# A change to a kernel

A Trainium2 kernel in raw Bass. Each change is traced through the code before it is run; then its result is given, and at the end why.

## The inputs

From the reference program:

~~~python
D_MODEL = 1024
BATCH = 1
SEQ = 256
DEPTH = 1
ML_HEADS = 4
ML_HEAD_DIM = 256
ML_W = ML_HEADS * ML_HEAD_DIM
ML_CHUNK = 64
SC_W = D_MODEL
CONV_K = 3
SB_HEADS = 16
SB_HEAD_DIM = 64
SB_W = SB_HEADS * SB_HEAD_DIM
SB_BLOCK = 128
N_BRANCH = 3
D_FF = 4 * D_MODEL
EPS = 1e-6
SPLIT_SIZES = (ML_W, ML_W, ML_W, ML_W, ML_HEADS, ML_HEADS,
               SC_W, SC_W, SC_W,
               SB_W, SB_W, SB_W,
               D_MODEL, D_MODEL, D_MODEL)
N_IN = sum(SPLIT_SIZES)
LRU_WIDTH = D_MODEL // 4
LRU_BLOCKS = 4
LRU_BLOCK_W = LRU_WIDTH // LRU_BLOCKS
LRU_CONV = 4
LRU_C = 8.0
GLA_HEADS = 4
GLA_DV = (D_MODEL // 4) // GLA_HEADS
GLA_DK = GLA_DV // 2
GLA_GATE_RANK = 16
GLA_TAU = 16.0
GLA_CHUNK = 64
MOBA_HEADS = 8
MOBA_DH = (D_MODEL // 2) // MOBA_HEADS
MOBA_BLOCK = 256
MOBA_TOPK = 3
MOBA_Q_CHUNK = 128
REL_BUCKETS = 32
REL_MAX_DIST = 128
D_FF_2 = -(-8 * D_MODEL // (3 * 256)) * 256
GLA_QK_W = GLA_HEADS * GLA_DK
GLA_V_W = GLA_HEADS * GLA_DV
RMS_EPS = 1e-6
def setup_inputs(seed=0):
    out = dict(first_inputs(seed))
    for name, value in second_inputs(seed + 1).items():
        if name != "x":
            out[name + "_2"] = value
    return out
def setup_inputs(seed=0):
    import zlib
    import numpy as np
    out = dict(_drawn_inputs(seed))
    spreads = {}
    factors = {'ml_norm_g': 4.042,
     'post_mix_norm_2': 3.472,
     'pre_ffn_norm_2': 3.398,
     'post_ffn_norm_2': 17.692,
     'lru_conv_b_2': 2.773,
     'lru_ba_2': 64.0,
     'lru_bx_2': 58.444,
     'gla_gate_b_2': 8.0,
     'gla_norm_2': 5.184,
     'rel_bias_2': 2.998}
    for name, (base, spread) in spreads.items():
        noise = np.random.default_rng([zlib.crc32(name.encode()), seed]).standard_normal(out[name].shape)
        drawn = base * np.exp(spread * noise) if base else spread * noise
        out[name] = __import__('jax').numpy.asarray(drawn.astype(out[name].dtype))
    for name, factor in factors.items():
        out[name] = (out[name] * factor).astype(out[name].dtype)
    return out
~~~

## The kernel

This version passes the check below. Parts that the changes do not touch are left out, as marked.

~~~python
from contextlib import ExitStack
import concourse.bass as bass
import concourse.mybir as mybir
F32 = mybir.dt.float32
F32R = mybir.dt.float32r
ALU = mybir.AluOpType
ACT = mybir.ActivationFunctionType
AX = mybir.AxisListType
P = 128
T = 256
TT = T // P
D = 1024
KD = D // P
NG = 512
# ... lines 15 to 17 left out
ML_H, ML_D = 4, 256
# ... lines 19 to 44 left out
K_ID, K_TRI, K_ONES, K_END = 0, P, 2 * P, 3 * P
# ... lines 46 to 90 left out
GROUPS = plan_groups()
# ... lines 92 to 95 left out
FIRST_U, LAST_U = {}, {}
for _u, (_n, _k, _m) in enumerate(UNITS):
    FIRST_U.setdefault(GROUPS[_n][0], _u)
    LAST_U[GROUPS[_n][0]] = _u
NU = len(UNITS)
# ... lines 101 to 107 stand in the diff
    return sum(eng in readers(GROUPS[m][0]) for m in range(n + 1))
TURNS = [("x", KD, "norm_mix_g"), ("ysb", KD, None), ("yml", KD, "ml_norm_g"), ("merged", KD, None),
         ("h2", KD, "norm_mlp_g"), ("h3", KD, "pre_mix_norm_2"), ("gla", 2, "gla_norm_2"),
# ... lines 111 to 118 left out
U_IF = 1
TURN_SB = ML0 + 6
TURN_ML = TURN_SB + 2
B2 = FIRST_U["lru"]
# ... lines 123 to 125 left out
def build(nc, dram, out):
    ctx = ExitStack()
    def sb(name, shape, dt=F32, stack=None):
        return (stack or ctx).enter_context(nc.sbuf_tensor(name, shape, dt))
    def sem(name):
        return ctx.enter_context(nc.semaphore(name))
# ... lines 132 to 134 left out
    xT_hi = sb("xT_hi", [P, KD, T], F32R)
    xT_lo = sb("xT_lo", [P, KD, T], F32R)
    x_tok = sb("x_tok", [P, TT, D])
    tok = sb("tok", [P, TT, D])
# ... lines 139 to 145 left out
    rstd = sb("rstd", [P, 7, TT])
# ... lines 147 to 150 left out
    ident = con[:, K_ID:K_ID + P]
    negtri = con[:, K_TRI:K_TRI + P]
    negones = con[:, K_ONES:K_ONES + P]
    mix, area = ExitStack(), ExitStack()
# ... lines 155 to 170 left out
    mlo = sb("mlo", [P, TT, D], stack=mix)
# ... lines 172 to 174 left out
    i_row = sb("i_row", [ML_H, T], stack=area)
    f_row = sb("f_row", [ML_H, T], stack=area)
    e_row = sb("e_row", [ML_H, T], stack=area)
    one_row = sb("one_row", [ML_H, T], stack=area)
    negm_row = sb("negm_row", [ML_H, T], stack=area)
    bm_row = sb("bm_row", [ML_H, T], stack=area)
    hot = sb("hot", [BUCKETS + 1, 2 * T], stack=area)
# ... lines 182 to 196 stand in the diff
    ml_sq = sb("ml_sq", [P, TT, ML_H], stack=mix)
    ml_ms = sb("ml_ms", [P, TT, ML_H], stack=mix)
    ml_rstd = sb("ml_rstd", [P, TT, ML_H], stack=mix)
    mix.close()
# ... lines 201 to 203 left out
    relu = sb("relu", [P, 2, 2 * NG], stack=ffn)
# ... lines 205 to 216 left out
    mixed = sb("mixed", [P, TT, D], stack=area)
# ... lines 218 to 227 left out
    GD = GLA_H * GLA_DV
# ... lines 229 to 246 left out
    acc = ctx.enter_context(nc.psum_tensor("acc", [P, 2, 2, NG], F32))
    M = [ctx.enter_context(nc.psum_tensor(f"m{i}", [P, NG], F32)) for i in range(4)]
    landed = [sem(f"landed{i}") for i in range(LANDS)]
    x_in = [sem(f"x_in{t}") for t in range(TT)]
    rows_in, con_in, small_in, gain_in, late_in = (
        sem(n) for n in ("rows_in", "con_in", "small_in", "gain_in", "late_in"))
    tab_out, copies_out, bias_in, stored = (sem(n) for n in ("tab_out", "copies_out", "bias_in", "stored"))
    half_hi, half_lo = sem("half_hi"), sem("half_lo")
    hi_ready, lo_ready, units_done = sem("hi_ready"), sem("lo_ready"), sem("units_done")
    read_act, read_dve = sem("read_act"), sem("read_dve")
# ... lines 257 to 271 stand in the diff
    sig_o = sem("sig_o")
    ml_s, ml_w, ml_wm, ml_p, ml_num, ml_y, ml_ss, ml_rs, yml_ready = (
# ... lines 274 to 280 stand in the diff
        sem(n) for n in ("g_sets", "glr_turned", "glr_ready", "g_gate", "g_ln", "g_min", "g_cum", "g_exp",
                         "g_qk", "g_at", "g_atc", "g_atm"))
    kl_turned, kl_ready, g_kv, g_state, g_o, g_osq, g_oss, g_rs, g_y, g_sig = (
        sem(n) for n in ("kl_turned", "kl_ready", "g_kv", "g_state", "g_o", "g_osq", "g_oss", "g_rs", "g_y",
                         "g_sig"))
    l_conv, l_gates, l_sig, l_exp, l_m2, l_mult, l_y, l_hi, l_lo, l_gin, l_gel, l_lam, l_sp, l_spn = (
        sem(n) for n in ("l_conv", "l_gates", "l_sig", "l_exp", "l_m2", "l_mult", "l_y", "l_hi", "l_lo",
                         "l_gin", "l_gel", "l_lam", "l_sp", "l_spn"))
    gate2_ready, sig2_ready, act2_ready = sem("gate2_ready"), sem("sig2_ready"), sem("act2_ready")
    act2_hi, act2_lo = sem("act2_hi"), sem("act2_lo")
# ... lines 291 to 297 left out
    def _(sp):
        for t in range(TT):
            sp.dma_start(x_tok[:, t, :], dram["x"][t * P:(t + 1) * P, :]).then_inc(x_in[t], 16)
        sp.dma_start(con[:], dram["con"]).then_inc(con_in, 16)
        sp.dma_start(rows[0:V_ROWS, :], dram["vectors"]).then_inc(rows_in, 16)
        def load(u):
            n, k, m = UNITS[u]
            _, weight, segs, *_ = GROUPS[n]
            if u >= LANDS:
                sp.wait_ge(lo_ready, u - LANDS + 1)
# ... lines 308 to 314 left out
        for u in range(NU):
            load(u)
# ... lines 317 to 323 stand in the diff
            if u == 5:
                sp.wait_ge(tab_ready, 1)
                sp.dma_start(by_distance.rearrange("a (h j) -> (a h) j", h=MB_H), tab[:]).then_inc(tab_out, 16)
            if u == SB0:
                sp.wait_ge(tab_out, 16)
                sp.dma_start(by_query, by_distance.to_broadcast([P, MB_H * 2 * T])).then_inc(copies_out, 16)
            if u == FIRST_U["up1"]:
                sp.wait_ge(turn_lo, TURN_AT["merged"] + 4)
# ... lines 332 to 338 stand in the diff
                        sp.dma_start(wab[:, i, c, :], dram[name][2 * c:2 * c + 2].rearrange("b i j -> (b i) j")
                                     ).then_inc(late_in, 16)
            if u == B2 + 5:
                sp.dma_start(gain_b[:], dram["post_mix_norm_2"].to_broadcast([P, D])).then_inc(gain_in, 16)
            if u == B2 + 9:
                sp.wait_ge(copies_out, 16)
# ... lines 345 to 350 left out
            if u == FIRST_U["dn0"]:
                sp.wait_ge(gained, 4)
                sp.dma_start(gain_b[:], dram["post_ffn_norm_2"].to_broadcast([P, D])).then_inc(gain_in, 16)
        for j in range(2):
            for t in range(TT):
                sp.wait_ge(x_half, 4 + 2 * j + t + 1)
                sp.dma_start(out[t * P:(t + 1) * P, j * NG:(j + 1) * NG], x_tok[:, t, j * NG:(j + 1) * NG]
                             ).then_inc(stored, 16)
        sp.wait_ge(stored, 32 * TT)
    LATE = 16 * (1 + 2 * LC)
    @block.tensor
    def _(pe):
        mm = nc.tensor.matmul
# ... lines 364 to 396 left out
        def product(u, between):
            n, k0, m = UNITS[u]
            name, _, _, kk, act, form = GROUPS[n]
            xh, xl = lhs_of(act)
            w, s = width(n), u % PARTS
            if k0 == 0 and n >= 2:
# ... lines 403 to 408 stand in the diff
            for k in range(m):
                if k == (m // 2 if u == 0 else 0):
                    pe.wait_ge(hi_ready, u + 1)
                    pe.wait_ge(lo_ready, u + 1)
                first, end = k0 + k == 0, k0 + k == kk - 1
# ... lines 414 to 417 left out
                if form == "tok":
                    for t in range(TT):
                        to = acc[:, n % 2, t, 0:w]
                        ts = slice(t * P, (t + 1) * P)
# ... lines 422 to 424 left out
                else:
                    for c in range(w // P):
                        to = acc[:, n % 2, c // 2, (c % 2) * T:(c % 2 + 1) * T]
# ... lines 428 to 454 left out
        def sb_scores(h):
            if h == 0:
                pe.wait_ge(read_dve, reads_before(G_AT["sbv1"], "dve"))
# ... lines 458 to 465 left out
        def sb_remain(h):
# ... lines 467 to 470 left out
            mm(z[:, P:T], negones, w[:, T:T + P], start=False, stop=True,
               skip_group_check=True).then_inc(sb_r, 1)
        def sb_values(h):
            pe.wait_ge(sb_am, h + 1)
# ... lines 475 to 481 stand in the diff
            v = slice(h * SB_D, (h + 1) * SB_D)
            mm(o[:, 0:SB_D], a[:, 0:P], sbv[:, 0, v], start=True, stop=True)
            mm(o[:, SB_D:2 * SB_D], a[:, P:T], sbv[:, 0, v], start=True, stop=False)
            mm(o[:, SB_D:2 * SB_D], a[:, T:T + P], sbv[:, 1, v], start=False, stop=True).then_inc(sb_av, 1)
# ... lines 486 to 505 stand in the diff
                for t in range(TT):
                    at = (i * TT + t) * ML_H
                    last = nc.tensor.transpose(M[2][:, at:at + ML_H], row[:, t * P:(t + 1) * P],
                                               ident[0:ML_H, 0:ML_H])
            last.then_inc(cols_turned, 1)
        def ml_scores(h):
            s, b = M[2 * (h % 2)], M[2 * (h % 2) + 1]
            if h < 2:
                pe.wait_ge(sb_a, SB_H)
                pe.wait_ge(sb_y, SB_H)
                pe.wait_ge(read_dve, reads_before(G_AT["mlv1"], "dve"))
# ... lines 517 to 523 left out
            mm(b[:, 0:T], sel[:, h * P:(h + 1) * P], negm_row[:, :], start=True, stop=True).then_inc(ml_s, 1)
# ... lines 525 to 575 left out
        def gla_scores():
            pe.wait_ge(g_qk, 3)
            for t in range(TT):
                ts = slice(t * P, (t + 1) * P)
# ... lines 580 to 595 left out
        def gla_values():
            pe.wait_ge(g_state, 1)
            pe.wait_ge(g_atm, 1)
            for t in range(TT):
                to = M[3][:, t * GD:(t + 1) * GD]
# ... lines 601 to 610 left out
        def lru_gates():
            pe.wait_ge(l_conv, 1)
            pe.wait_ge(late_in, LATE)
            pe.wait_ge(row_ready, 2)
            for i in range(2):
                for c in range(LC):
                    for b in range(2):
                        bs = slice(64 * b, 64 * b + 64)
                        last = mm(M[2 * i + b][bs, c * T:(c + 1) * T], wab[bs, i, c, :], lw[bs, 0, c, :],
                                  start=True, stop=True)
            last.then_inc(l_gates, 1)
# ... lines 622 to 635 left out
        def between(u, k):
            if (u, k) == (LAST_U["psc1"], 2):
                pe.wait_ge(read_dve, reads_before(G_AT["psc0"], "dve"))
                turn("merged", tok, half=0)
            if (u, k) == (FIRST_U["out0"], 2):
                pe.wait_ge(read_dve, reads_before(G_AT["psc1"], "dve"))
                turn("merged", tok, half=1)
            if (u, k) == (LAST_U["out1"], 2):
                pe.wait_ge(read_dve, reads_before(G_AT["out0"], "dve"))
                turn("h2", x_tok, half=0)
            if (u, k) == (FIRST_U["up0"], 2):
                pe.wait_ge(read_dve, reads_before(G_AT["out1"], "dve"))
# ... lines 648 to 650 left out
            if (u, k) == (LAST_U["down1"], 2):
                pe.wait_ge(xg_ready, 1)
                pe.wait_ge(row_ready, 1)
                turn("h3", tok, half=0)
# ... lines 655 to 668 stand in the diff
            if (u, k) == (B2 + 10, 2):
                gla_additions()
            if (u, k) == (B2 + 11, 2):
# ... lines 672 to 684 left out
        for u in range(NU):
# ... lines 686 to 691 left out
            if u == 0:
                pe.wait_ge(small_in, 80)
                pe.wait_ge(pool_set, 1)
                pe.wait_ge(turn_hi, KD // 2)
                pe.wait_ge(turn_lo, KD // 2)
# ... lines 697 to 704 stand in the diff
            if 1 <= i <= SB_H:
                sb_remain(i - 1)
# ... lines 707 to 715 left out
            if u == TURN_SB:
                pe.wait_ge(sb_y, SB_H)
                pe.wait_ge(ml_y, ML_H)
                turn("ysb", tok)
            if u == TURN_ML:
                pe.wait_ge(yml_ready, 1)
                turn("yml", mlo)
            if u == B2 + 3:
                lru_gates()
            if u == B2 + 4:
                gla_gate()
            if u == B2 + 9:
                gla_keys()
            between(u, UNITS[u][2])
    @block.scalar
    def _(act):
        steps = [0]
        squares_done = [0]
        activate = nc.scalar.activation
        def link(ins):
            steps[0] += 1
            ins.then_inc(act_step, 1)
            act.wait_ge(act_step, steps[0])
        def split(u):
# ... lines 740 to 746 left out
            activate(whi[:, u % PARTS, 0:m, 0:w], land[:, u % LANDS, 0:m, 0:w], ACT.Copy).then_inc(hi_ready, 1)
        def square(j, src, junk, halves):
            for t in range(TT):
                cols = slice(halves[0] * NG, (halves[-1] + 1) * NG)
                ins = activate(junk, src[:, t, cols], ACT.Square, scale=D ** -0.5,
                               accum_out=squares[:, j, halves[0], t:t + 1])
                if t < TT - 1:
                    link(ins)
            squares_done[0] += 1
            ins.then_inc(sq_act, 1)
            act.wait_ge(sq_act, squares_done[0])
        def scale(j, src, count):
            act.wait_ge(rstd_ready, j + 1)
            activate(tok[:, 0, :], src[:, 0, :], ACT.Copy, scale=rstd[:, j, 0:1]).then_inc(norm_act, 1)
        def turn_split(stage, hi, k_to=0, bank=0, half=None):
            _, kk, gain = [s for s in TURNS if s[0] == stage][0]
            for b in range(kk // 2) if half is None else (2 * half, 2 * half + 1):
# ... lines 764 to 767 left out
                else:
                    for i in range(2):
                        g = V_AT[gain] + 2 * b + i
                        last = activate(hi[:, k_to + 2 * b + i, :], M[bank + b][:, i * T:(i + 1) * T], ACT.Copy,
                                        scale=vecs[:, g:g + 1])
# ... lines 773 to 882 left out
        activate(whi[:, 0, 0:UK // 2, :], land[:, 0, 0:UK // 2, :], ACT.Copy).then_inc(half_hi, 1)
        turn_split("x", xT_hi, half=0)
        activate(whi[:, 0, UK // 2:, :], land[:, 0, UK // 2:, :], ACT.Copy).then_inc(hi_ready, 1)
        turn_split("x", xT_hi, half=1)
        split(1)
        for u in range(NU):
            n = UNITS[u][0]
            name = GROUPS[n][0]
            ends = u == LAST_U[name]
            if u == MB_TURN1[0] + 1:
                turn_split("moba1", y2T_hi, LC + 4, 1)
            if u == FIRST_U["out0"]:
# ... lines 895 to 902 stand in the diff
                square(5, x_tok, tok[:, 0, 0:NG], (0,))
                act.wait_ge(x_half, 4)
                turn_split("h4", xT_hi, half=1)
                square(5, x_tok, tok[:, 0, 0:NG], (1,))
            if u != LAST_U["mix1"]:
                split(u + 2)
# ... lines 909 to 915 stand in the diff
                turn_split("merged", ysbT_hi, half=0)
            if u == LAST_U["out1"]:
                act.wait_ge(read_dve, reads_before(G_AT["out0"], "dve"))
                square(1, x_tok, tok[:, 0, 0:NG], (0,))
                turn_split("h2", xT_hi, half=0)
            if u == LAST_U["down0"] + 1:
                act.wait_ge(xg_ready, 1)
# ... lines 923 to 926 left out
            if u == U_IF + 2:
                act.wait_ge(rows_ready, 1)
                link(activate(e_row[:, :], f_row[:, :], ACT.Abs))
                link(activate(e_row[:, :], e_row[:, :], ACT.Exp, scale=-1.0))
                activate(e_row[:, :], e_row[:, :], ACT.Ln, bias=1.0).then_inc(e_ready, 1)
            if u == U_IF + 6:
                act.wait_ge(cols_turned, 1)
                act.wait_ge(c_ready, 1)
                activate(floor_col[:].rearrange("p t h -> p (t h)"), M[2][:, TT * ML_H:2 * TT * ML_H], ACT.Exp,
                         scale=-1.0).then_inc(floor_ready, 1)
# ... lines 937 to 946 left out
            if ends and name[:3] == "mlo":
                j = int(name[3])
                product_done(name)
                activate(mlo[:, :, j * NG:(j + 1) * NG], acc[:, n % 2], ACT.Exp, scale=-1.0).then_inc(read_act, 1)
            if ends and name[:3] in ("gsb", "gml", "gsc"):
                product_done(name)
                if name != "gsb0":
                    act.wait_ge(read_dve, reads_before(n - 1, "dve"))
                activate(gate[:], acc[:, n % 2], ACT.Sigmoid).then_inc(read_act, 1)
# ... lines 956 to 958 left out
                turn_split("yml", ymlT_hi)
            if ends and name[:3] == "scb":
# ... lines 961 to 969 stand in the diff
                if j >= 2:
                    act.wait_ge(a_lo, j - 1)
                activate(relu2[:, j % 2, :], relu[:, j % 2, :], ACT.Square).then_inc(act_step, 1)
                steps[0] += 1
# ... lines 974 to 983 stand in the diff
                lru_sigmoids()
                lru_decays()
            if u == B2 + 5:
                gla_logs()
            if u == B2 + 6:
                gla_exps()
            if u == B2 + 7:
                lru_root()
            if u == B2 + 9:
                gla_copies()
            if u == B2 + 10:
                act.wait_ge(read_dve, reads_before(G_AT["gout"], "dve"))
                activate(gsig[:], gout[:], ACT.Sigmoid).then_inc(g_sig, 1)
            if u == B2 + 11:
# ... lines 998 to 1004 left out
            if ends and name == "mv":
                product_done(name)
                for t in range(TT):
                    last = activate(mbv[:, t, :], acc[:, n % 2, t, :], ACT.Copy, scale=factor3[:, t:t + 1])
                last.then_inc(read_act, 1)
            if ends and name[:3] == "mix" or ends and name[:2] == "dn":
# ... lines 1011 to 1022 stand in the diff
                j = int(name[2:])
                act.wait_ge(gate2_ready, j + 1)
                activate(sig2[:, j % 2, :], act2[:, j % 2, :], ACT.Sigmoid).then_inc(sig2_ready, 1)
                act.wait_ge(act2_ready, j + 1)
                activate(a2T_hi[:, 2 * j:2 * j + 2, :].rearrange("p a b -> p (a b)"), act2[:, j % 2, :],
                         ACT.Copy).then_inc(act2_hi, 1)
    @block.vector
    def _(dve):
        v = nc.vector
        steps = [0]
        def link(ins):
            steps[0] += 1
            ins.then_inc(dve_step, 1)
            dve.wait_ge(dve_step, steps[0])
        def split(u):
# ... lines 1038 to 1043 left out
            v.tensor_tensor(wlo[:, u % PARTS, 0:m, 0:w], land[:, u % LANDS, 0:m, 0:w],
                            whi[:, u % PARTS, 0:m, 0:w].bitcast(F32), ALU.subtract).then_inc(lo_ready, 1)
        def scale(j, src):
# ... lines 1047 to 1062 left out
        def turn_split(stage, hi, lo, k_to=0, bank=0, half=None):
# ... lines 1064 to 1156 left out
        def gla_scaled():
            dve.wait_ge(g_exp, 4)
            dve.wait_ge(read_dve, reads_before(G_AT["gqk"], "dve"))
            v.scalar_tensor_tensor(out=qd, in0=gqk[:, 0, :], scalar=float(GLA_DK) ** -0.5, in1=gla[:, 3],
                                   op0=ALU.mult, op1=ALU.mult).then_inc(g_qk, 1)
            v.tensor_tensor(kd, gqk[:, 1, :], gla[:, 4], ALU.mult).then_inc(g_qk, 1)
            v.tensor_tensor(kl, gqk[:, 1, :], gla[:, 5], ALU.mult).then_inc(g_qk, 1)
# ... lines 1164 to 1206 left out
        def lru_conv():
            dve.wait_ge(g_sets, 1)
            dve.wait_ge(read_dve, reads_before(G_AT["lru"], "dve"))
            for tap in reversed(range(LRU_TAPS)):
                for c in range(LC):
                    r = V_AT["lru_conv_w_2"] + tap * LC + c
                    w, x = vecs[:, r:r + 1], lruT[:, c, tap:tap + T]
                    if tap == LRU_TAPS - 1:
                        last = v.tensor_scalar(lw[:, 0, c, :], x, w, None, ALU.mult)
                    else:
                        last = v.scalar_tensor_tensor(out=lw[:, 0, c, :], in0=x, scalar=w, in1=lw[:, 0, c, :],
                                                      op0=ALU.mult, op1=ALU.add)
                link(last)
            for c in range(LC):
# ... lines 1221 to 1226 stand in the diff
            v.tensor_tensor(lw[:, 6], lw[:, 6], g, ALU.mult).then_inc(l_gin, 1)
        def lru_scan():
            dve.wait_ge(l_exp, 1)
            a, p, q, m2 = lw[:, 3], lw[:, 4], lw[:, 5], lw[:, 6]
            link(v.tensor_tensor(q, a, a, ALU.mult))
            link(v.scalar_tensor_tensor(out=m2, in0=q, scalar=1.0, in1=p, op0=ALU.add, op1=ALU.mult))
            v.tensor_scalar(m2, m2, ROOT_FLOOR, None, ALU.max).then_inc(l_m2, 1)
# ... lines 1234 to 1243 left out
        def lru_rest():
            dve.wait_ge(l_hi, 1)
            v.tensor_tensor(y2T_lo[:, 0:LC, :], lw[:, 7], y2T_hi[:, 0:LC, :].bitcast(F32),
                            ALU.subtract).then_inc(l_lo, 1)
# ... lines 1248 to 1255 left out
        def relu_rest(name):
            j = int(name[2:])
            dve.wait_ge(a_hi, j + 1)
            v.tensor_tensor(aT_lo[:, 4 * j:4 * j + 4, :].rearrange("p a b -> p (a b)"), relu2[:, j % 2, :],
                            aT_hi[:, 4 * j:4 * j + 4, :].rearrange("p a b -> p (a b)").bitcast(F32),
                            ALU.subtract).then_inc(a_lo, 1)
        def act2_rest(name):
            j = int(name[2:])
            dve.wait_ge(act2_hi, j + 1)
            v.tensor_tensor(a2T_lo[:, 2 * j:2 * j + 2, :].rearrange("p a b -> p (a b)"), act2[:, j % 2, :],
                            a2T_hi[:, 2 * j:2 * j + 2, :].rearrange("p a b -> p (a b)").bitcast(F32),
# ... lines 1267 to 1272 stand in the diff
                    v.scalar_tensor_tensor(out=x_tok[:, t, cols], in0=mixed[:, t, cols], scalar=rstd[:, j, t:t + 1],
                                           in1=x_tok[:, t, cols], op0=ALU.mult, op1=ALU.add).then_inc(x_half, 1)
# ... lines 1275 to 1281 left out
        v.tensor_tensor(wlo[:, 0, 0:UK // 2, :], land[:, 0, 0:UK // 2, :], whi[:, 0, 0:UK // 2, :].bitcast(F32),
                        ALU.subtract).then_inc(half_lo, 1)
# ... lines 1284 to 1286 left out
        v.tensor_tensor(wlo[:, 0, UK // 2:, :], land[:, 0, UK // 2:, :], whi[:, 0, UK // 2:, :].bitcast(F32),
                        ALU.subtract).then_inc(lo_ready, 1)
        turn_split("x", xT_hi, xT_lo, half=1)
        split(1)
        for u in range(NU):
            n = UNITS[u][0]
            name = GROUPS[n][0]
            ends = u == LAST_U[name]
# ... lines 1295 to 1300 left out
            if u == FIRST_U["up0"]:
                turn_split("h2", xT_hi, xT_lo, half=1)
                make_diag(0, 1)
# ... lines 1304 to 1324 stand in the diff
                turn_split("h2", xT_hi, xT_lo, half=0)
            if u == LAST_U["down1"]:
                turn_split("h3", xT_hi, xT_lo, half=0)
# ... lines 1328 to 1332 left out
                take_row(2)
            if u - 1 in [LAST_U[f"up{i}"] for i in range(D_FF // NG)]:
# ... lines 1335 to 1348 stand in the diff
                                            op0=ALU.min, op1=ALU.subtract))
                link(v.tensor_tensor_scan(bm_row[:, :], one_row[:, :], f_row[:, :], 0.0, ALU.mult, ALU.add))
                link(v.tensor_tensor(i_row[:, :], i_row[:, :], bm_row[:, :], ALU.subtract))
                link(v.tensor_tensor_scan(negm_row[:, :], i_row[:, :], i_row[:, :], 0.0, ALU.max, ALU.max))
                link(v.tensor_tensor(bm_row[:, :], bm_row[:, :], negm_row[:, :], ALU.add))
                v.tensor_scalar(negm_row[:, :], negm_row[:, :], -1.0, None, ALU.mult).then_inc(scans_ready, 1)
# ... lines 1355 to 1367 left out
            if ends and name[:3] in ("sbq", "sbk", "mlq", "mlk"):
                j = int(name[3])
                to = {"sbq": sbqT, "sbk": sbkT, "mlq": mlqT, "mlk": mlkT}[name[:3]]
# ... lines 1371 to 1419 left out
            if ends and name[:3] in ("psb", "pml", "psc"):
# ... lines 1421 to 1424 left out
                if name[:3] == "psb":
                    v.tensor_tensor(m, acc[:, n % 2], gate[:], ALU.mult).then_inc(read_dve, 1)
                else:
                    link(v.tensor_tensor(gated[:], acc[:, n % 2], gate[:], ALU.mult))
                    v.tensor_tensor(m, m, gated[:], ALU.add).then_inc(read_dve, 1)
            if ends and name[:3] == "out" or ends and name[:4] == "down":
# ... lines 1431 to 1433 left out
                v.tensor_tensor(x, acc[:, n % 2], x, ALU.add).then_inc(read_dve, 1)
            if ends and name[:4] == "down":
                dve.wait_ge(read_dve, reads_before(n, "dve"))
                dve.wait_ge(gain_in, 16)
                cols = slice(j * NG, (j + 1) * NG)
                v.tensor_tensor(tok[:, :, cols], x_tok[:, :, cols],
                                gain_a[:, cols].unsqueeze(1).to_broadcast([P, TT, NG]), ALU.mult).then_inc(xg_ready, 1)
            if ends and name[:2] == "up":
# ... lines 1442 to 1444 left out
                if j >= 2:
                    dve.wait_ge(a_hi, j - 1)
# ... lines 1447 to 1463 stand in the diff
            if u == B2 + 11:
                lru_rest()
# ... lines 1466 to 1471 left out
            if ends and name in ("mqk0", "mqk1", "gqk", "gv", "gout", "lru"):
# ... lines 1473 to 1487 left out
                else:
                    to = {"gv": gv, "gout": gout}[name]
# ... lines 1490 to 1492 left out
                last.then_inc(read_dve, 1)
            if ends and name[:3] == "mix" or ends and name[:2] == "dn":
                j = int(name[-1])
                product_done(name)
# ... lines 1497 to 1502 stand in the diff
                residual(4)
            if ends and name == "dn1":
                residual(6)
            if ends and name[:2] == "gu":
# ... lines 1507 to 1515 left out
                v.tensor_tensor(up2[:, j % 2, :].rearrange("p (a b) -> p a b", b=T), acc[:, n % 2, 1, :].rearrange(
                    "p (a b) -> p a b", b=T), along(2), ALU.mult).then_inc(read_dve, 1)
                dve.wait_ge(sig2_ready, j + 1)
                dve.wait_ge(read_dve, reads_before(n, "dve"))
# ... lines 1520 to 1525 left out
        def link(ins):
            steps[0] += 1
            ins.then_inc(pool_step, 1)
            pool.wait_ge(pool_step, steps[0])
# ... lines 1530 to 1579 left out
        link(g.affine_select(out=gattn[:], in_=gattn[:], pattern=[[0, GLA_H], [0, TT], [1, P]],
                             compare_op=ALU.is_ge, fill=0.0, base=0, channel_multiplier=-1))
# ... lines 1582 to 1613 left out
def kernel(**inputs):
# ... lines 1615 to 1619 left out
    arrays = {}
    arrays["vectors"] = np.concatenate([np.asarray(inputs[name]).reshape(n, P) for name, n in VECS])
    for name in INPUTS:
# ... lines 1623 to 1629 stand in the diff
        arrays[name] = np.ascontiguousarray(a)
    arrays.update(constants())
    dram = {name: nc.dram_tensor("in_" + name, a.shape, F32, kind="ExternalInput").ap() for name, a in arrays.items()}
# ... lines 1633 to 1636 left out
~~~

## The check

Each version is built for the chip and then run in the instruction-level simulator with its race detector on. The run must end, and the outputs must be finite and agree with the reference within bounds. A version can fail by a data race, a semaphore race, a deadlock, NaN or inf, wrong values, a read of memory that it has not written, or a refusal by the build. The simulator fills memory that was never written with NaN and refuses most reads of bytes that still belong to an earlier tile.

## Change 1, to the kernel above

~~~diff
--- before.py
+++ after.py
@@ -101,7 +101,7 @@
 def width(n):
     return sum(w for _, w in GROUPS[n][2])
 def readers(name):
-    if name[:3] in ("mlo", "gsb", "gml", "gsc", "mix", "mv") or name[:2] == "dn":
+    if name[:3] in ("mlo", "gsb", "gml", "gsc", "mix") or name[:2] in ("mv", "dn"):
         return ("act",)
     return ("dve",)
 def reads_before(n, eng):
@@ -182,15 +182,14 @@
     tab = sb("tab", [MB_H, 2 * T], stack=area)
     rel33 = sb("rel33", [BUCKETS + 1, MB_H], stack=area)
     w_if = sb("w_if", [P, KD, 2 * ML_H], stack=area)
-    w_if_hi = sb("w_if_hi", [P, KD, 2 * ML_H], F32R, stack=area)
-    w_if_lo = sb("w_if_lo", [P, KD, 2 * ML_H], F32R, stack=area)
+    w_if_hi = sb("w_if_hi", [P, KD, 2, 8, ML_H], F32R, stack=area)
+    w_if_lo = sb("w_if_lo", [P, KD, 2, 8, ML_H], F32R, stack=area)
     area.close()
     yscT_hi = sb("yscT_hi", [P, KD, T], F32R, stack=mix)
     yscT_lo = sb("yscT_lo", [P, KD, T], F32R, stack=mix)
     sbw = sb("sbw", [P, 2, 3 * P], stack=mix)
     sba = sb("sba", [P, 2, 3 * P], stack=mix)
-    if_tok = sb("if_tok", [P, TT, 2 * ML_H], stack=mix)
-    b_if = sb("b_if", [P, 2 * ML_H], stack=mix)
+    b_if = sb("b_if", [ML_H, 2], stack=mix)
     c_col = sb("c_col", [P, TT, ML_H], stack=mix)
     floor_col = sb("floor_col", [P, TT, ML_H], stack=mix)
     ml_den = sb("ml_den", [P, 4, TT], stack=mix)
@@ -257,15 +256,16 @@
     turned, turn_hi, turn_lo = sem("turned"), sem("turn_hi"), sem("turn_lo")
     sq_act, rstd_ready, factor_ready = sem("sq_act"), sem("rstd_ready"), sem("factor_ready")
     diag_ready, row_made, row_ready = sem("diag_ready"), sem("row_made"), sem("row_ready")
+    bank_squared = sem("bank_squared")
     xg_ready, gained, x_half = sem("xg_ready"), sem("gained"), sem("x_half")
     norm_act, norm_dve = sem("norm_act"), sem("norm_dve")
     act_step, dve_step, pool_step = sem("act_step"), sem("dve_step"), sem("pool_step")
     vecs_turned, vecs_ready, tab_done, tab_ready = (
         sem(n) for n in ("vecs_turned", "vecs_ready", "tab_done", "tab_ready"))
     pool_set = sem("pool_set")
-    if_hi, if_lo, if_done, if_ready = sem("if_hi"), sem("if_lo"), sem("if_done"), sem("if_ready")
-    rows_turned, rows_ready, e_ready, scans_ready = (
-        sem(n) for n in ("rows_turned", "rows_ready", "e_ready", "scans_ready"))
+    if_hi, if_lo, if_done = sem("if_hi"), sem("if_lo"), sem("if_done")
+    rows_ready, e_ready, scans_ready = (
+        sem(n) for n in ("rows_ready", "e_ready", "scans_ready"))
     cols_turned, c_ready, floor_ready = sem("cols_turned"), sem("c_ready"), sem("floor_ready")
     sb_z, sb_log, sb_t, sb_tm, sb_r, sb_a, sb_am, sb_av, sb_y = (
         sem(n) for n in ("sb_z", "sb_log", "sb_t", "sb_tm", "sb_r", "sb_a", "sb_am", "sb_av", "sb_y"))
@@ -274,7 +274,6 @@
         sem(n) for n in ("ml_s", "ml_w", "ml_wm", "ml_p", "ml_num", "ml_y", "ml_ss", "ml_rs", "yml_ready"))
     ysc_hi, ysc_lo = sem("ysc_hi"), sem("ysc_lo")
     a_hi, a_lo = sem("a_hi"), sem("a_lo")
-    x_done = sem("x_done")
     mb_s, mb_logit, mb_max_ready, mb_e, mb_pt, mb_p, mb_av, mb_y = (
         sem(n) for n in ("mb_s", "mb_logit", "mb_max_ready", "mb_e", "mb_pt", "mb_p", "mb_av", "mb_y"))
     g_sets, glr_turned, glr_ready, g_gate, g_ln, g_min, g_cum, g_exp, g_qk, g_at, g_atc, g_atm = (
@@ -317,7 +316,7 @@
             if u == 1:
                 sp.dma_start(w_if[:], dram["w_in"][:, C_IF:C_IF + 2 * ML_H].rearrange(
                     "(k p) n -> p k n", p=P)).then_inc(small_in, 16)
-                sp.dma_start(b_if[:], dram["b_if"].to_broadcast([P, 2 * ML_H])).then_inc(small_in, 16)
+                sp.dma_start(b_if[:], dram["b_if"]).then_inc(small_in, 16)
                 sp.dma_start(hot[:], dram["hot"]).then_inc(small_in, 16)
                 sp.dma_start(sel[:], dram["sel"]).then_inc(small_in, 16)
                 sp.dma_start(rel33[0:BUCKETS, :], dram["rel_bias_2"]).then_inc(small_in, 16)
@@ -332,7 +331,7 @@
                 sp.wait_ge(turn_hi, TURN_AT["merged"] + 4)
                 sp.dma_start(gain_a[:], dram["norm_final_g"].to_broadcast([P, D])).then_inc(gain_in, 16)
             if u == B2 + 4:
-                sp.wait_ge(x_done, 1)
+                sp.wait_ge(factor_ready, 1)
                 sp.dma_start(gw2[:], dram["gla_gate_w2_2"]).then_inc(late_in, 16)
                 for i, name in enumerate(("lru_wa_2", "lru_wx_2")):
                     for c in range(LC):
@@ -403,6 +402,8 @@
                 for eng, seen in (("act", read_act), ("dve", read_dve)):
                     if eng in readers(GROUPS[n - 2][0]):
                         pe.wait_ge(seen, reads_before(n - 2, eng))
+                if GROUPS[n - 2][0][:3] == "mix":
+                    pe.wait_ge(gained, 2 * int(GROUPS[n - 2][0][3]) + 2)
             if u == 0:
                 pe.wait_ge(half_hi, 1)
                 pe.wait_ge(half_lo, 1)
@@ -475,7 +476,7 @@
             if h < 2:
                 pe.wait_ge(c_ready, 1)
                 pe.wait_ge(floor_ready, 1)
-                pe.wait_ge(if_ready, 1)
+                pe.wait_ge(rows_ready, 1)
             else:
                 pe.wait_ge(sb_y, h - 1)
             o, a = M[2 + h % 2], sba[:, h % 2]
@@ -486,20 +487,13 @@
         def if_gates():
             pe.wait_ge(if_hi, 1)
             pe.wait_ge(if_lo, 1)
-            for t in range(TT):
-                to, ts = M[3][:, t * 8:(t + 1) * 8], slice(t * P, (t + 1) * P)
-                for k in range(KD):
-                    mm(to, xT_hi[:, k, ts], w_if_hi[:, k, :], start=k == 0, stop=False)
-                    mm(to, xT_hi[:, k, ts], w_if_lo[:, k, :], start=False, stop=False)
-                    last = mm(to, xT_lo[:, k, ts], w_if_hi[:, k, :], start=False, stop=k == KD - 1)
+            to = M[3][0:2 * 8 * ML_H, 0:T]
+            for k in range(KD):
+                hi, lo = (w[:, k].rearrange("p i r h -> p (i r h)") for w in (w_if_hi, w_if_lo))
+                mm(to, hi, xT_hi[:, k, :], start=k == 0, stop=False)
+                mm(to, hi, xT_lo[:, k, :], start=False, stop=False)
+                last = mm(to, lo, xT_hi[:, k, :], start=False, stop=k == KD - 1)
             last.then_inc(if_done, 1)
-        def if_rows():
-            pe.wait_ge(if_ready, 1)
-            for i in range(2):
-                for t in range(TT):
-                    last = nc.tensor.transpose(M[2][0:ML_H, (i * TT + t) * P:(i * TT + t + 1) * P],
-                                               if_tok[:, t, i * ML_H:(i + 1) * ML_H], ident)
-            last.then_inc(rows_turned, 1)
         def if_cols():
             pe.wait_ge(scans_ready, 1)
             for i, row in enumerate((i_row, bm_row)):
@@ -655,14 +649,14 @@
             if (u, k) == (B2, 2):
                 pe.wait_ge(xg_ready, 2)
                 turn("h3", tok, half=1)
-            if (u, k) == (B2 + 1, 2):
+            if (u, k) == (B2 + 1, 3):
                 spread(1, "h3")
             if (u, k) == (FIRST_U["gu0"], 2):
                 pe.wait_ge(x_half, 4)
                 turn("h4", x_tok, half=1)
             if (u, k) == (FIRST_U["gu0"] + 1, 2):
                 spread(2, "h4")
-            if (u, k) == (B2 + 4, 2):
+            if (u, k) == (B2 + 4, 3):
                 gla_rank()
             if (u, k) == (B2 + 9, 2):
                 gla_scores()
@@ -697,8 +691,6 @@
                 mm(M[1][0:MB_H, :], rel33[:, :], hot[:, :], start=True, stop=True).then_inc(tab_done, 1)
             if u == U_IF:
                 if_gates()
-            if u == U_IF + 2:
-                if_rows()
             if u == U_IF + 6:
                 if_cols()
             i = u - SB0
@@ -895,8 +887,11 @@
                 turn_split("merged", ysbT_hi, half=1)
             if u == FIRST_U["up0"]:
                 turn_split("h2", xT_hi, half=1)
+                square(1, x_tok, tok[:, 0, 0:NG], (1,))
             if u == B2:
                 turn_split("h3", xT_hi, half=1)
+                square(2, x_tok, relu[:, 0, 0:NG], (1,))
+                square(3, tok, relu[:, 0, 0:NG], (1,))
             if u == FIRST_U["gu0"]:
                 turn_split("h4", xT_hi, half=0)
                 split(u + 1)
@@ -909,7 +904,9 @@
             moba_steps([(u - 1, UNITS[u - 1][2])])
             if u == 0:
                 act.wait_ge(small_in, 80)
-                activate(w_if_hi[:], w_if[:], ACT.Copy).then_inc(if_hi, 1)
+                activate(w_if_hi[:].rearrange("p k i r h -> p (k i) r h"),
+                         w_if[:].rearrange("p k (i h) -> p (k i) h", i=2).unsqueeze(2).to_broadcast(
+                             [P, 2 * KD, 8, ML_H]), ACT.Copy).then_inc(if_hi, 1)
                 act.wait_ge(tab_done, 1)
                 activate(tab[:, :], M[1][0:MB_H, :], ACT.Copy).then_inc(tab_ready, 1)
             if u == LAST_U["psc1"]:
@@ -961,9 +958,6 @@
                 j = int(name[3])
                 act.wait_ge(read_dve, reads_before(n, "dve"))
                 activate(yscT_hi[:, 4 * j:4 * j + 4, :], conv[:], ACT.Copy).then_inc(ysc_hi, 1)
-            if ends and name == "out1":
-                act.wait_ge(read_dve, reads_before(n, "dve"))
-                square(1, x_tok, tok[:, 0, 0:NG], (1,))
             if ends and name[:2] == "up":
                 j = int(name[2:])
                 act.wait_ge(read_dve, reads_before(n, "dve"))
@@ -974,10 +968,6 @@
                 act.wait_ge(act_step, steps[0])
                 activate(aT_hi[:, 4 * j:4 * j + 4, :].rearrange("p a b -> p (a b)"), relu2[:, j % 2, :],
                          ACT.Copy).then_inc(a_hi, 1)
-            if ends and name == "down1":
-                act.wait_ge(xg_ready, 2)
-                square(2, x_tok, relu[:, 0, 0:NG], (1,))
-                square(3, tok, relu[:, 0, 0:NG], (1,))
             if u == B2 - 6:
                 lru_log()
             if u == B2 + 4:
@@ -1011,12 +1001,13 @@
                 half = int(name[-1])
                 first = 0 if name[:3] == "mix" else 4
                 product_done(name)
-                for t in range(TT):
-                    act.wait_ge(gained, first + 2 * half + t + 1)
-                    ins = activate(tok[:, 0, 0:NG], acc[:, n % 2, t, :], ACT.Square, scale=D ** -0.5,
+                for t in reversed(range(TT)):
+                    if t == 0:
+                        act.wait_ge(gained, first + 2 * half + 1)
+                    ins = activate(tok[:, t, 0:NG], acc[:, n % 2, t, :], ACT.Square, scale=D ** -0.5,
                                    accum_out=squares[:, 4 if first == 0 else 6, half, t:t + 1])
-                    if t < TT - 1:
-                        link(ins)
+                    if t > 0:
+                        ins.then_inc(bank_squared, 1)
                 ins.then_inc(read_act, 1)
                 act.wait_ge(read_act, reads_before(n, "act"))
             if ends and name[:2] == "gu":
@@ -1221,6 +1212,7 @@
                 r = V_AT["lru_conv_b_2"] + c
                 last = v.tensor_scalar(lw[:, 0, c, :], lw[:, 0, c, :], vecs[:, r:r + 1], None, ALU.add)
             last.then_inc(l_conv, 1)
+        def lru_gate_arg():
             g = lruT[:, LC:2 * LC, LRU_TAPS - 1:]
             link(v.tensor_tensor(lw[:, 6], g, g, ALU.mult))
             link(v.tensor_scalar(lw[:, 6], lw[:, 6], 0.044715, 1.0, ALU.mult, ALU.add))
@@ -1267,6 +1259,7 @@
                             ALU.subtract).then_inc(act2_lo, 1)
         def residual(j):
             dve.wait_ge(rstd_ready, j + 1)
+            dve.wait_ge(gained, 4 if j == 4 else 8)
             for half in range(2):
                 for t in range(TT):
                     cols = slice(half * NG, (half + 1) * NG)
@@ -1304,21 +1297,26 @@
             if u == B2:
                 turn_split("h3", xT_hi, xT_lo, half=1)
                 make_diag(1, 3)
-                for t in range(TT):
-                    last = v.tensor_scalar(x_tok[:, t, :], tok[:, t, :], rstd[:, 2, t:t + 1], None, ALU.mult)
-                last.then_inc(x_done, 1)
             if u == FIRST_U["gu0"]:
                 turn_split("h4", xT_hi, xT_lo, half=0)
                 split(u + 1)
                 turn_split("h4", xT_hi, xT_lo, half=1)
                 make_diag(2, 5)
+            if u == B2 + 2:
+                lru_conv()
+            if u == B2 + 8:
+                gla_scaled()
             if u == B2 + 10:
                 gla_keys()
             if u != LAST_U["mix1"]:
                 split(u + 2)
             if u == 0:
                 dve.wait_ge(if_hi, 1)
-                v.tensor_tensor(w_if_lo[:], w_if[:], w_if_hi[:].bitcast(F32), ALU.subtract).then_inc(if_lo, 1)
+                v.tensor_tensor(w_if_lo[:].rearrange("p k i r h -> p (k i) r h"),
+                                w_if[:].rearrange("p k (i h) -> p (k i) h", i=2).unsqueeze(2).to_broadcast(
+                                    [P, 2 * KD, 8, ML_H]),
+                                w_if_hi[:].rearrange("p k i r h -> p (k i) r h").bitcast(F32),
+                                ALU.subtract).then_inc(if_lo, 1)
             if u == LAST_U["psc1"]:
                 turn_split("merged", ysbT_hi, ysbT_lo, half=0)
             if u == LAST_U["out1"]:
@@ -1335,14 +1333,12 @@
                 relu_rest(GROUPS[UNITS[u - 1][0]][0])
             if u - 1 in [LAST_U[f"gu{i}"] for i in range(D_FF2 // GU)]:
                 act2_rest(GROUPS[UNITS[u - 1][0]][0])
-            if u == U_IF:
+            if u == U_IF + 1:
                 dve.wait_ge(if_done, 1)
-                v.tensor_tensor(if_tok[:], M[3][:, 0:TT * 2 * ML_H].rearrange("p (t c) -> p t c", t=TT),
-                                b_if[:].unsqueeze(1).to_broadcast([P, TT, 2 * ML_H]), ALU.add).then_inc(if_ready, 1)
-            if u == U_IF + 2:
-                dve.wait_ge(rows_turned, 1)
-                link(v.tensor_copy(i_row[:, :], M[2][0:ML_H, 0:T]))
-                v.tensor_copy(f_row[:, :], M[2][0:ML_H, T:2 * T]).then_inc(rows_ready, 1)
+                v.tensor_copy(i_row[:, :], M[3][0:ML_H, 0:T])
+                link(v.tensor_copy(f_row[:, :], M[3][8 * ML_H:9 * ML_H, 0:T]))
+                v.tensor_scalar(i_row[:, :], i_row[:, :], b_if[:, 0:1], None, ALU.add)
+                v.tensor_scalar(f_row[:, :], f_row[:, :], b_if[:, 1:2], None, ALU.add).then_inc(rows_ready, 1)
             if u == U_IF + 4:
                 dve.wait_ge(e_ready, 1)
                 link(v.scalar_tensor_tensor(out=f_row[:, :], in0=f_row[:, :], scalar=0.0, in1=e_row[:, :],
@@ -1447,17 +1443,18 @@
                 v.scalar_tensor_tensor(out=relu[:, j % 2, :].rearrange("p (a b) -> p a b", b=T),
                                        in0=flat.rearrange("p (a b) -> p a b", b=T), scalar=0.0,
                                        in1=along(4), op0=ALU.max, op1=ALU.mult).then_inc(read_dve, 1)
-            if u == B2 + 2:
-                lru_conv()
             if u == B2 - 5:
                 lru_decay()
             if u == B2 + 4:
+                lru_gate_arg()
                 gla_rank()
             if u == B2 + 5:
                 gla_cumulative()
                 lru_scan()
-            if u == B2 + 8:
-                gla_scaled()
+            if u == B2 + 9:
+                for t in range(TT):
+                    ins = v.tensor_scalar(x_tok[:, t, :], tok[:, t, :], rstd[:, 2, t:t + 1], None, ALU.mult)
+                link(ins)
             if u == B2 + 10:
                 lru_result()
                 gla_states()
@@ -1497,6 +1494,8 @@
                 dve.wait_ge(gain_in, 32 if name[:3] == "mix" else 48)
                 cols = slice(j * NG, (j + 1) * NG)
                 for t in range(TT):
+                    if t == 1:
+                        dve.wait_ge(bank_squared, j + (1 if name[:3] == "mix" else 3))
                     v.tensor_tensor(mixed[:, t, cols], acc[:, n % 2, t, :], gain_b[:, cols],
                                     ALU.mult).then_inc(gained, 1)
             if ends and name == "mix1":
@@ -1623,7 +1622,9 @@
         if name in vector_rows:
             continue
         a = np.asarray(inputs[name])
-        if name == "lru_wa_2" or name == "lru_wx_2":
+        if name == "b_if":
+            a = a.reshape(2, ML_H).T
+        elif name == "lru_wa_2" or name == "lru_wx_2":
             a = a.reshape(a.shape[1:])
         elif name != "rel_bias_2":
             a = a.reshape(-1, a.shape[-1])
~~~

### Trace

1. Hunks in order.
- `readers`: "mv" moves into the `name[:2]` test.
- `w_if_hi`/`w_if_lo` become [P, 8, 2, 8, 4]; `if_tok` goes; `b_if` becomes [4, 2].
- Semaphores: `bank_squared` is new; `if_ready`, `rows_turned`, `x_done` go.
- SP: `b_if` loaded directly; at B2+4 `factor_ready` replaces `x_done`.
- PE: extra `gained` wait after mix; `sb_values` waits `rows_ready`; `if_gates` writes `M[3][0:64, 0:256]`; `if_rows` goes; two `between` keys go from 2 to 3.
- ACT: second-half squares 1, 2 and 3 move; broadcast copy into `w_if_hi`; mix/dn squares reversed.
- DVE: `lru_conv` split and moved, `gla_scaled` moved, x_tok scaling moved to B2+9, gate rows rewritten, mix/dn wait added.
- Host: `b_if` reshaped to (2, 4) and transposed.

2. `readers`. Names "mix0" and "mv" still give ("act",); name[:2] of "mix0" is "mi". Counts are unchanged.

3. Gate weights. Column index is i*32 + r*4 + h. The source `w_if` column is i*4 + h, so `(k i)` merges with stride 4 and gives [P, 16, 4]; the broadcast yields [P, 16, 8, 4], three free dims, matching the output. Row 0 of the product is input head 0, row 32 is forget head 0. DVE reads `M[3][0:ML_H]` and `M[3][8*ML_H:9*ML_H]`, which is 32:36, a quadrant start. `to` is 64 partitions by 1024 bytes, one bank. Terms are hi·hi, hi·x_lo, lo·x_hi, started at k=0 and stopped at k=7. Values agree with the removed form.

4. Do the larger weights collide? Printed `area` tensors were 6*1024 + 2048 + 2048 + 32 + 256 + 512 = 11040 bytes; they become 14624. After `area.close()`, yscT_hi and yscT_lo cover 16384 bytes of the reused space. By the printed tensors alone, the extra bytes fall under yscT_lo, which is written after the scb products, long after `if_done`. Lines 172 to 174 are left out; even a spill into sbw would meet writers that run after PE passed `if_gates`. No overlap in time results.

5. Who writes `b_if` before DVE reads it? `small_in` gets five DMAs, 80. PE waits 80 at u=0 before its `if_done`; DVE waits `if_done`. The host array is 4 by 2 with column 0 input biases, column 1 forget biases, as `b_if[:, 0:1]` and `b_if[:, 1:2]` require.

6. DVE at u=2: two copies, the second linked, then two in-place adds. The first copy carries no semaphore of its own. The Trainium skill's PSUM page says the VectorE queue is strict FIFO, and its vector page warns that a same-engine read-after-write needs a wait or an intervening op. The wait on the second copy, which follows the first in that FIFO, supplies it. `i_row` is next read at u=5, after `e_ready`, which follows ACT's `rows_ready` wait at u=3. `f_row` is likewise covered.

7. Bank M[3] after the gates: `sb_values` h<2 waits `rows_ready`, whose instruction follows both PSUM copies. M[2] is first written in `if_cols` after `scans_ready`, itself after the x turns were consumed. The removed `if_rows` took no other needed wait with it.

8. Mix/dn. ACT squares t=1 first and increments `bank_squared`; then for t=0 it waits `gained` first+2*half+1. DVE multiplies t=0, then waits `bank_squared`. Values: mix0 1, mix1 2, dn0 3, dn1 4; the thresholds j+1 and j+3 give 1, 2, 3, 4. `gained` after t=0 is 1, 3, 5, 7, matching ACT's waits. Each (n%2, t) is its own 2 KiB bank, so at no time do ACT and DVE share one. Neither waits for the other's later step, so no cycle.

9. Could PE overwrite the accumulator while DVE still reads t=1? `read_act` now ends with t=0 and does not cover that read. The added line waits `gained` 2 after mix0 and 4 after mix1, which does. dn0 and dn1 close the program's final groups as `LAST_U["dn1"]` and `residual(6)` use them; no product reuses their banks. That gap closes.

10. Junk writes to `tok[:, 1, 0:NG]` are new. DVE reads `tok` at B2+9. The mix products need `lo_ready` splits and `y2T_lo` that DVE issues after B2+9, and ACT waits `product_done`. Ordered.

11. Moved squares. At FIRST_U["up0"] the h2 half-1 split waits for PE's turn, which followed `read_dve` of out1, so x_tok is complete. At B2 the h3 half-1 turn followed `xg_ready` 2. The removed waits are implied. sq_act order stays 1, 2, 3. DVE's `make_diag(1, 3)` follows the split on DVE and ACT squares follow the same split, so no cycle. Its body is left out.

12. x_tok scaling at B2+9: between B2 and B2+9 the only printed x_tok reader is ACT's square 2. Its rstd result is needed for the h3 rows, so it precedes. Readers after are `residual(4)` on DVE behind `link(ins)` and later `x_half` users. Values hold.

13. `factor_ready` in place of `x_done`: its increment is left out. The DMAs target gw2 and wab; ACT's relu junk must be done if they alias. The name suggests a value made from the h3 statistics, but the line is unseen.

14. `lru_conv` before the split at B2+2: the old place also preceded the group reads in the loop, so lru ended by B2+1; its `read_dve` wait is already met. `lru_gate_arg` runs before `lru_scan`, so lw[:, 6] is filled and consumed in order. ACT's split precedes its B2+4 work, so DVE's split(B2+6) is not blocked. `gla_scaled` at B2+8 needs `g_exp` from ACT's B2+6. No loop.

15. Keys (B2+1, 3) and (B2+4, 3) need units of at least three k steps; h3 arrives in halves of four, consistent with four per unit.

16. Weighing: no fault is certain. The riskiest new access is DVE's t=1 read of the mix accumulator, closed by `pe.wait_ge(gained, 2 * int(GROUPS[n - 2][0][3]) + 2)`; the remaining doubt is the unseen `factor_ready`. The forecast is a pass.

Verdict before the run: it passes the check (chance of passing: 80 in 100).

### Result

The version passed the check.

## Why change 1 passed

A near version failed with a data race:

~~~text
RaceCondition: Single-core race (core 0)
READ(mixed) without proper synchronization with prior op WRITE(mixed) which is DVE instruction #478, but this READ is only synchronized with DVE instructions through #477.
Prior Instruction I-9474 : DVE TensorTensor wait:S[bank_squared]>=2 out=[dt.float32@mixed_set+1536:[[2048, 128], [1, 512]]] in=[dt.float32@acc_set+512:[[2048, 128], [1, 512]], dt.float32@gain_b_set+512:[[1024, 128], [1, 512]]] op=AluOpType.mult  update:S[gained]++1
[cut]
~~~

From that version to this one (the hunks that bear on the fault; 22 others are left out):

~~~diff
--- before.py
+++ after.py
@@ -1269,4 +1260,5 @@
         def residual(j):
             dve.wait_ge(rstd_ready, j + 1)
+            dve.wait_ge(gained, 4 if j == 4 else 8)
             for half in range(2):
                 for t in range(TT):
~~~

The most exposed place is `residual`, and `dve.wait_ge(gained, 4 if j == 4 else 8)` keeps it right. Before the change, ACT's last square of mix1 waited for `gained` 4, so `rstd_ready`, on which `residual(4)` waits, likely carried DVE's last write of `mixed` with it (the code that raises it is not printed). With `reversed(range(TT))`, ACT squares t=1 before DVE multiplies it and waits only for `gained` 3 in mix1, 7 in dn1. On that reading `rstd_ready` then says nothing of the fourth or eighth multiply.

The near version lacks this wait; its reversed order is not printed, but the wait on `bank_squared` in its message points to it. Its message names the write waiting on `bank_squared` >= 2, to `mixed_set+1536`: t=1, columns from 512, mix1. The read is likely the `residual(4)` operand `mixed[:, t, cols]` at half 1, t 1: the message does not name that instruction, but `residual` holds the only printed read of `mixed`.

The rule comes from the message: the read counts as synchronized only through #477, so for a reader on DVE queue order does not cover #478. The Trainium skill's Vector engine page agrees that the drain does not make a same-engine read-after-write safe, yet reports that one intervening op removed the stale read it measured. Three other `residual` multiplies precede that read; the effect on a chip is not run.

The trace in hindsight. The forecast was right. Step 16 rested it on step 9's wait. In step 8 the `gained` values 1, 3, 5, 7 and `bank_squared` values 1 to 4 recount correctly. Step 8 stopped short of the consequence that 3 and 7 leave the fourth and eighth multiply outside `rstd_ready`. Step 1 leaves out the `residual` hunk, and no later step takes up that wait, so the main risk was never closed. Step 16 is wrong to call the t=1 accumulator read the riskiest new access: the near version failed on the read of `mixed`. Step 9 cites `LAST_U["dn1"]`, which no printed line writes out; the printed test is `if ends and name == "dn1":`, where `ends` compares `u` with `LAST_U[name]`. Steps 4, 9, 11, 12, 13, 14 and 15 rest partly on left-out lines or guesses about group order. The pass settles the `factor_ready` doubt in the simulator only.

To carry over. When a change reorders one engine's work so that it waits for a smaller count, check every later reader that relied on the old count through that engine's semaphore, including readers on the writer's own queue.
